# Main and tail phases rearranged: weight low-part subtraction moved from GpSimd to VectorE, row gathers issued alone on GpSimd, ticket scheme replaced by a turn count over three row buffers

A Trainium2 kernel in raw Bass, reviewed for correctness before it was run.

## The reference

~~~python
import math
import jax, jax.numpy as jnp
from jax import lax
import numpy as np
D_MODEL = 2048
BATCH = 1
SEQ = 512
DEPTH = 1
CHUNK = 64
Q_BLOCK = 128
HEAD_DIM = 128
N_FOX_HEADS = 8
N_SB_HEADS = 8
D_FOX = N_FOX_HEADS * HEAD_DIM
D_SB = N_SB_HEADS * HEAD_DIM
D_MIX = D_FOX + D_SB
D_IN = 4 * D_FOX + 3 * D_SB + N_FOX_HEADS
N_KEYS = 128
N_EXPERTS = N_KEYS * N_KEYS
PEER_HEADS = 8
PEER_TOPK = 16
PEER_DKEY = 256
PEER_HALF = PEER_DKEY // 2
PEER_TOK_BLOCK = 128
EPS = 1e-6
kernel_name = "fox_stickbreak_peer_hybrid_block"
def rmsnorm(x, g):
    xf = x.astype(jnp.float32)
    r = lax.rsqrt(jnp.mean(xf * xf, axis=-1, keepdims=True) + EPS)
    return (xf * r).astype(x.dtype) * g
def fox_block(q_blk, k_ctx, v_ctx, c_q, c_k, t0):
    logits = jnp.einsum('bhqd,bhkd->bhqk', q_blk, k_ctx,
                        preferred_element_type=jnp.float32) * (HEAD_DIM ** -0.5)
    logits = logits + c_q[..., :, None] - c_k[..., None, :]
    tq = t0 + jnp.arange(q_blk.shape[2])
    tk = jnp.arange(k_ctx.shape[2])
    mask = tk[None, :] <= tq[:, None]
    logits = jnp.where(mask, logits, -jnp.inf)
    p = jax.nn.softmax(logits, axis=-1)
    return jnp.einsum('bhqk,bhkd->bhqd', p.astype(v_ctx.dtype), v_ctx)
def stick_breaking_block(q_blk, k_ctx, v_ctx, t0):
    z = jnp.einsum('bhqd,bhkd->bhqk', q_blk, k_ctx,
                   preferred_element_type=jnp.float32) * (HEAD_DIM ** -0.5)
    tq = t0 + jnp.arange(q_blk.shape[2])
    tk = jnp.arange(k_ctx.shape[2])
    mask = tk[None, :] < tq[:, None]
    log_beta = jax.nn.log_sigmoid(z)
    log_1mb = jnp.where(mask, jax.nn.log_sigmoid(-z), 0.0)
    suffix = lax.cumsum(log_1mb, axis=3, reverse=True) - log_1mb
    a = jnp.where(mask, jnp.exp(log_beta + suffix), 0.0)
    return jnp.einsum('bhqk,bhkd->bhqd', a.astype(v_ctx.dtype), v_ctx)
def hybrid_mixer(xn, w_in, b_forget, q_norm_g, k_norm_g, w_out):
    B, S, _ = xn.shape
    proj = xn @ w_in
    def heads(t, n_heads):
        return t.reshape(B, S, n_heads, HEAD_DIM).transpose(0, 2, 1, 3)
    o = 0
    q_f = rmsnorm(heads(proj[..., o:o + D_FOX], N_FOX_HEADS), q_norm_g); o += D_FOX
    k_f = rmsnorm(heads(proj[..., o:o + D_FOX], N_FOX_HEADS), k_norm_g); o += D_FOX
    v_f = heads(proj[..., o:o + D_FOX], N_FOX_HEADS); o += D_FOX
    gate_f = jax.nn.sigmoid(proj[..., o:o + D_FOX]); o += D_FOX
    q_s = heads(proj[..., o:o + D_SB], N_SB_HEADS); o += D_SB
    k_s = heads(proj[..., o:o + D_SB], N_SB_HEADS); o += D_SB
    v_s = heads(proj[..., o:o + D_SB], N_SB_HEADS); o += D_SB
    f_logit = proj[..., o:o + N_FOX_HEADS].astype(jnp.float32) + b_forget
    log_f = jax.nn.log_sigmoid(f_logit)
    c = jnp.cumsum(log_f, axis=1).transpose(0, 2, 1)
    fox_out, sb_out = [], []
    for i in range(S // Q_BLOCK):
        t0 = i * Q_BLOCK
        end = t0 + Q_BLOCK
        fox_out.append(fox_block(q_f[:, :, t0:end], k_f[:, :, :end], v_f[:, :, :end],
                                 c[:, :, t0:end], c[:, :, :end], t0))
        sb_out.append(stick_breaking_block(q_s[:, :, t0:end], k_s[:, :, :end],
                                           v_s[:, :, :end], t0))
    fox = jnp.concatenate(fox_out, axis=2).transpose(0, 2, 1, 3).reshape(B, S, D_FOX)
    sb = jnp.concatenate(sb_out, axis=2).transpose(0, 2, 1, 3).reshape(B, S, D_SB)
    mixed = jnp.concatenate([fox * gate_f, sb], axis=-1)
    return mixed @ w_out
def peer_ffn(xn, w_pq, sub_keys, u, v):
    B, S, D = xn.shape
    T = B * S
    xt = xn.reshape(T, D)
    q = (xt @ w_pq).reshape(T, PEER_HEADS, 2, PEER_HALF)
    s = jnp.einsum('thcd,hcnd->thcn', q, sub_keys,
                   preferred_element_type=jnp.float32)
    s1, i1 = lax.top_k(s[:, :, 0], PEER_TOPK)
    s2, i2 = lax.top_k(s[:, :, 1], PEER_TOPK)
    cand = (s1[..., :, None] + s2[..., None, :]).reshape(T, PEER_HEADS, PEER_TOPK * PEER_TOPK)
    cidx = (i1[..., :, None] * N_KEYS + i2[..., None, :]).reshape(T, PEER_HEADS, PEER_TOPK * PEER_TOPK)
    top_s, pos = lax.top_k(cand, PEER_TOPK)
    idx = jnp.take_along_axis(cidx, pos, axis=-1)
    g = jax.nn.softmax(top_s, axis=-1).astype(xn.dtype)
    n_blk = T // PEER_TOK_BLOCK
    E = PEER_HEADS * PEER_TOPK
    def block(args):
        xb, ib, gb = args
        ub = u[ib]
        h = jax.nn.gelu(jnp.einsum('ted,td->te', ub, xb), approximate=False)
        vb = v[ib]
        return jnp.einsum('te,ted->td', gb * h, vb)
    out = lax.map(block, (xt.reshape(n_blk, PEER_TOK_BLOCK, D),
                          idx.reshape(n_blk, PEER_TOK_BLOCK, E),
                          g.reshape(n_blk, PEER_TOK_BLOCK, E)))
    return out.reshape(B, S, D)
def setup_inputs(seed: int = 0) -> dict:
    key = jax.random.key(seed)
    ks = jax.random.split(key, 14)
    f32 = jnp.float32
    nrm = lambda k, shape, scale: jax.random.normal(k, shape, f32) * scale
    return {
        "x": jax.random.normal(ks[0], (BATCH, SEQ, D_MODEL), f32),
        "attn_norm_g": 1.0 + nrm(ks[1], (DEPTH, D_MODEL), 0.02),
        "w_in": nrm(ks[2], (DEPTH, D_MODEL, D_IN), D_MODEL ** -0.5),
        "b_forget": 3.0 + nrm(ks[3], (DEPTH, N_FOX_HEADS), 0.5),
        "q_norm_g": 1.0 + nrm(ks[4], (DEPTH, HEAD_DIM), 0.02),
        "k_norm_g": 1.0 + nrm(ks[5], (DEPTH, HEAD_DIM), 0.02),
        "w_out": nrm(ks[6], (DEPTH, D_MIX, D_MODEL), D_MIX ** -0.5),
        "ffn_norm_g": 1.0 + nrm(ks[7], (DEPTH, D_MODEL), 0.02),
        "w_peer_q": nrm(ks[8], (DEPTH, D_MODEL, PEER_HEADS * PEER_DKEY), D_MODEL ** -0.5),
        "peer_sub_keys": nrm(ks[9], (DEPTH, PEER_HEADS, 2, N_KEYS, PEER_HALF), PEER_HALF ** -0.5),
        "peer_u": nrm(ks[10], (DEPTH, N_EXPERTS, D_MODEL), D_MODEL ** -0.5),
        "peer_v": nrm(ks[11], (DEPTH, N_EXPERTS, D_MODEL), PEER_HEADS ** -0.5),
    }
def reference(x, attn_norm_g, w_in, b_forget, q_norm_g, k_norm_g, w_out,
              ffn_norm_g, w_peer_q, peer_sub_keys, peer_u, peer_v):
    h = x
    for l in range(DEPTH):
        xn = rmsnorm(h, attn_norm_g[l])
        h = h + hybrid_mixer(xn, w_in[l], b_forget[l], q_norm_g[l], k_norm_g[l], w_out[l])
        hn = rmsnorm(h, ffn_norm_g[l])
        h = h + peer_ffn(hn, w_peer_q[l], peer_sub_keys[l], peer_u[l], peer_v[l])
    return h
_drawn_inputs = setup_inputs
def setup_inputs(seed=0):
    import zlib
    import numpy as np
    out = dict(_drawn_inputs(seed))
    spreads = {}
    factors = {'q_norm_g': 7.606, 'k_norm_g': 6.608}
    for name, (base, spread) in spreads.items():
        noise = np.random.default_rng([zlib.crc32(name.encode()), seed]).standard_normal(out[name].shape)
        drawn = base * np.exp(spread * noise) if base else spread * noise
        out[name] = __import__('jax').numpy.asarray(drawn.astype(out[name].dtype))
    for name, factor in factors.items():
        out[name] = (out[name] * factor).astype(out[name].dtype)
    return out
~~~

## The kernel before

This version passed the check below.

Parts that the change does not touch are left out, as marked.

~~~python
from contextlib import ExitStack
import concourse.bass as bass
from concourse import mybir
F32 = mybir.dt.float32
F32R = mybir.dt.float32r
BF16 = mybir.dt.bfloat16
U32 = mybir.dt.uint32
ALU = mybir.AluOpType
ACT = mybir.ActivationFunctionType
AX = mybir.AxisListType
P = 128
T = 512
D = 2048
TB = T // P
KC = D // P
HD = 128
NFOX = 8
NSB = 8
HEADS = NFOX + NSB
PH = 8
TOPK = 16
NKEYS = 128
GRP = 4
NGRP = NKEYS // GRP
CH = D // 512
LAG = 9
DB = TB - 1
TD = DB * P
NMAIN = NGRP - LAG
GT = 32
NGC = TD // GT
SLOTS = PH * TOPK
TILES0, TILES = 6, 10
GM = 5
GTAIL = (2, 1)
G_TAIL0 = GM * NMAIN
EPS = 1e-6
SCALE = float(HD) ** -0.5
LOWEST = -3.0e38
MASKED = -1.0e30
N_FOX = 1
N_SB = N_FOX + 4 * NFOX
N_OUT = N_SB + 3 * NSB
N_PQ = N_OUT + CH * (HEADS // 4)
N_PRO = N_PQ + 2 * PH
N_MAIN = N_PRO + GRP * LAG
N_TAIL = N_MAIN + 2 * GRP * NMAIN
N_END = N_TAIL + GRP * LAG
assert TILES0 + DB * TILES == GRP * LAG
assert G_TAIL0 + (LAG // 2) * sum(GTAIL) + 1 == SLOTS
M_PQ = N_OUT
M_PRO = M_PQ + 2 * PH
M_MAIN = M_PRO + GRP * LAG
MAIN_BUF = (0, 1, 2, 0, 1, 2, 0, 1, 2, 1)
TAIL_BUF = (0, 1, 2, 0, 1, 2)
MAIN_BACK = (4, 2, 4, 3, 3, 3, 3, 3, 3, 2)
TAIL_BACK = (3, 2, 3, 3, 3, 3)
TICKETS = 4
TOPK_STEPS = 21
FOX_OFF = [P * i * (i + 1) // 2 for i in range(TB + 1)]
COL_OFF = [0]
for _j in range(TB):
    COL_OFF.append(COL_OFF[-1] + P * (TB - _j))
TRI = FOX_OFF[TB]
def build(nc, x, attn_g, w_in, b_forget, q_g, k_g, w_out, ffn_g, ffn_row, w_pq, sub_keys, u, v, u_rows,
          v_rows, out):
    ctx = ExitStack()
    with ctx:
        def sb(name, shape, dt=F32):
            return ctx.enter_context(nc.sbuf_tensor(name, shape, dt))
        def sem(name):
            return ctx.enter_context(nc.semaphore(name))
        score_dram = nc.dram_tensor("score_scratch", [TB, P, 2 * PH * NKEYS], F32, kind="Internal").ap()
        gate_dram = nc.dram_tensor("gate_scratch", [NGC, P, NKEYS * GT], F32, kind="Internal").ap()
        act_dram = nc.dram_tensor("act_scratch", [NKEYS, P, TD], F32, kind="Internal").ap()
# ... lines 76 to 145 left out
        banks = [ctx.enter_context(nc.psum_tensor(f"bank{b}", [P, 512], F32)) for b in range(8)]
        gemm_bank = [banks[4], banks[5]]
        CHUNK_BANKS = [[banks[6], banks[7], banks[4], banks[5]], banks[0:4]]
        GATE_BANKS = [banks[6], banks[7], banks[3], banks[1]]
        DENSE_BANKS = [[banks[6], banks[7], banks[3]], banks[0:3]]
# ... lines 151 to 231 left out
        def load(sp, k, src, i=0, stride=0):
# ... lines 233 to 235 left out
            else:
                sp.wait_ge(lo_done, k - 1 + stride * i)
            sp.dma_start(raw[s][:], src).then_inc(raw_loaded[s], 16)
        def split_hi(act, k, i=0, stride=0):
            s = k % 2
            act.wait_ge(raw_loaded[s], 16 * (k // 2 + 1) + 8 * stride * i)
            if not (isinstance(i, int) and k + stride * i < 2):
                act.wait_ge(unit_done, k - 1 + stride * i)
            nc.scalar.activation(wh[s][:], raw[s][:], ACT.Copy).then_inc(hi_done, 1)
        def split_lo(pool, k, i=0, stride=0):
            s = k % 2
            pool.wait_ge(hi_done, k + 1 + stride * i)
            nc.gpsimd.tensor_tensor(wl[s][:], raw[s][:], wh[s][:].bitcast(F32),
                                    ALU.subtract).then_inc(lo_done, 1)
        def gemm(pe, k, m, i=0, stride=0, mstride=0, width=T, between=None):
            s, b = k % 2, m % 2
            w_h = wh[s][:].rearrange("p (c e) -> p c e", e=P)
            w_l = wl[s][:].rearrange("p (c e) -> p c e", e=P)
            pe.wait_ge(lo_done, k + 1 + stride * i)
            if not (isinstance(i, int) and m + mstride * i < 2):
                pe.wait_ge(freed[b], m // 2 + (mstride // 2) * i)
            dst = gemm_bank[b][:, 0:width]
            for c in range(KC):
# ... lines 259 to 262 left out
                if c == KC - 1:
                    last.then_inc(unit_done, 1)
                if between is not None and c % 2 == 1:
                    between(c // 2)
        def chunk_unit(pe, k, set_, first, final, a_hi, a_lo, prev, i=0, stride=0):
            s = k % 2
            w_h = wh[s][:].rearrange("p (e n) -> p e n", e=GRP)
            w_l = wl[s][:].rearrange("p (e n) -> p e n", e=GRP)
            pe.wait_ge(lo_done, k + 1 + stride * i)
            for e in range(GRP):
                for tb, bank in enumerate(set_):
# ... lines 274 to 283 left out
            mm.then_inc(unit_done, 1)
        def add_chunk(dve, k, done, c, set_, i=0, stride=0, dstride=0):
            for tb, bank in enumerate(set_):
                if tb < len(set_) - 1:
# ... lines 288 to 320 left out
        def norm_dve(dve, z):
# ... lines 322 to 340 left out
            def rest(n):
                g, a, tb = 16 * z + n, n % 4, n // 4
                dve.wait_ge(xh_done, g + 1)
                nc.vector.tensor_tensor(
                    xl[:, 4 * a:4 * a + 4, tb * P:(tb + 1) * P],
                    scaled[g % 2].rearrange("p (c t) -> p c t", c=4),
                    xh[:, 4 * a:4 * a + 4, tb * P:(tb + 1) * P].bitcast(F32),
                    ALU.subtract).then_inc(xl_done, 1)
            scale_rows(0)
            scale_rows(1)
# ... lines 351 to 360 left out
                for a in range(4):
                    g = 16 * z + 4 * tb + a
                    if tb >= 2:
                        pe.wait_ge(gained, g - 7)
                    bank = banks[(4 * tb + a) % 8]
                    for j in range(4):
                        c = 4 * a + j
                        mm = nc.tensor.transpose(bank[:, j * P:(j + 1) * P],
                                                 rows[tb % 2][:, c * P:(c + 1) * P], ident[:])
                    mm.then_inc(turned, 1)
        def zero(n):
            return isinstance(n, int) and n <= 0
        def in_main(j, g=0, ahead=0):
            b = MAIN_BUF[j]
            per = MAIN_BUF.count(b)
            return (g * len(MAIN_BUF) + (len(MAIN_BUF) * ahead + j), b,
                    g * per + (per * ahead + MAIN_BUF[:j].count(b) + 1), MAIN_BACK[j])
        def in_tail(j, i=0, ahead=0):
            b = TAIL_BUF[j]
            per = TAIL_BUF.count(b)
            return (i * len(TAIL_BUF) + (2 * G_TAIL0 + len(TAIL_BUF) * ahead + j), b,
                    i * per + (MAIN_BUF.count(b) * NMAIN + per * ahead + TAIL_BUF[:j].count(b) + 1), TAIL_BACK[j])
        def wait_from(eng, s, n):
            if not zero(n):
                eng.wait_ge(s, n)
        def evacuated(eng, m, i=0, ms=0):
            eng.wait_ge(freed[m % 2], m // 2 + 1 + (ms // 2) * i)
        def fox_at(buf, i):
            return buf[:, FOX_OFF[i]:FOX_OFF[i + 1]]
        def col_at(buf, j):
            return buf[:, COL_OFF[j]:COL_OFF[j + 1]]
        def mixed_at(h):
            if isinstance(h, int):
                return mixed[:, h * T:(h + 1) * T]
            return mixed[:, bass.ds(h * T, T)]
        @block.sync
        def _(sp):
# ... lines 398 to 423 left out
            sp.dma_start(keysT, sub_keys).then_inc(keys_loaded, 16)
            def store_scores(j0, i=0):
                j = j0 + 2 * i
                sp.wait_ge(score_out, j + 1)
                sp.dma_start(score_dram_j[j], s_out[j0 % 2].rearrange("p (b n) -> p b n", b=TB)
                             ).then_inc(score_stored[j0 % 2], 16)
            load(sp, N_PQ + 2, w_pq[2])
            with sp.Fori(0, 6) as i:
# ... lines 432 to 437 left out
            store_scores(13)
            load(sp, N_PRO + 1, u[1])
            store_scores(14)
            store_scores(15)
            def store_h(et, m, slot, i=0, ms=0):
                evacuated(sp, m, i, ms)
                sp.dma_start(act_dram[et], h_out[slot]).then_inc(h_stored[slot], 16)
            for s in range(2):
                sp.wait_ge(score_stored[s], 16 * PH)
            sp.sem_inc(gate_stored, 16)
            for s in range(2):
                sp.sem_inc(h_stored[s], 16)
            sp.sem_inc(gather_used, TICKETS)
            sp.wait_ge(xtok_done, 1)
            sp.dma_start(s_cur, score_dram[TB - 1]).then_inc(cur_loaded, 16)
            for k in range(TILES0):
                load(sp, N_PRO + k + 2, u[k + 2])
                if k:
                    store_h(k - 1, M_PRO + k - 1, (k - 1) % 2)
            sp.wait_ge(topk_step, TOPK_STEPS)
            sp.dma_start(s_cur, score_dram[0]).then_inc(cur_loaded, 16)
            with sp.Fori(0, DB) as t:
                for j in range(TILES):
                    k = TILES0 + j
                    load(sp, N_PRO + k + 2, u[t * TILES + (k + 2)], t, TILES)
# ... lines 463 to 466 left out
                    if j >= TILES - 4:
                        q = j - (TILES - 4)
                        sp.wait_ge(gate_out, t * 32 + (8 * q + 8 + len(GATE_BANKS)))
                        sp.dma_start(gate_dram[t * 4 + q], gate_piece).then_inc(gate_stored, 16)
            k = TILES0 + DB * TILES - 1
# ... lines 472 to 484 left out
            load_group(0)
            def main_sp(g, last):
                for k in range(8):
                    kk = k + 2
# ... lines 489 to 502 left out
                    if k == 5:
                        load_gates(g + 1)
            with sp.Fori(0, NMAIN - 1) as g:
                main_sp(g, False)
            main_sp(NMAIN - 1, True)
            def tail_sp(i, r):
                sp.wait_ge(w_lo, i * 8 + 4 * (NMAIN + r + 1))
                load_group(i * 2 + (NMAIN + 1 + r))
                for c in range(CH):
                    load(sp, N_TAIL + 4 * r + c + 2, v[i * 8 + (4 * NMAIN + 4 * r + c + 2)], i, 8)
            with sp.Fori(0, LAG // 2) as i:
                tail_sp(i, 0)
                tail_sp(i, 1)
            for n in range(2, CH):
                load(sp, N_END - CH + n, v[CH * NGRP - CH + n])
            out_t = out.rearrange("(b p) d -> p b d", p=P)
            for c in range(CH):
                sp.wait_ge(chunk_out, 24 + 3 * (4 * (NGRP - 1) + c + 1))
                sp.dma_start(out_t[:, 0:DB, c * 512:(c + 1) * 512],
                             acc[:, 0:DB, c * 512:(c + 1) * 512]).then_inc(y_stored, 16)
            sp.wait_ge(gather_used, TICKETS + 2 * SLOTS)
            sp.dma_start(out_t[:, DB, :], acc[:, DB, :]).then_inc(y_stored, 16)
            sp.wait_ge(y_stored, 16 * (CH + 1))
        @block.gpsimd
        def _(pool):
            nc.gpsimd.memset(ones[:], 1.0)
            nc.gpsimd.memset(neg_ones, -1.0)
            nc.gpsimd.memset(ident[:], 0.0)
            nc.gpsimd.memset(fox_mask, 0.0)
            nc.gpsimd.memset(eps[:], EPS)
            nc.gpsimd.memset(cl, 0.0)
            nc.gpsimd.memset(cr, 0.0).then_inc(const_base, 1)
            pool.wait_ge(const_base, 1)
            nc.gpsimd.memset(cl[32:40], -1.0)
            nc.gpsimd.memset(cr[0:PH], 1.0).then_inc(const_base, 1)
            pool.wait_ge(const_base, 2)
            nc.gpsimd.iota(iota128[:], [[1, P]], base=0, channel_multiplier=0,
                           allow_small_or_imprecise_dtypes=True)
            nc.gpsimd.iota(iota16[:], [[1, TOPK]], base=0, channel_multiplier=0,
                           allow_small_or_imprecise_dtypes=True)
            nc.gpsimd.affine_select(out=neg_tri, in_=neg_ones, compare_op=ALU.is_ge, fill=0.0,
                                    base=0, pattern=[[-1, P]], channel_multiplier=1)
            nc.gpsimd.affine_select(out=strict, in_=ones[:], compare_op=ALU.is_gt, fill=0.0,
                                    base=0, pattern=[[1, P]], channel_multiplier=-1)
            nc.gpsimd.affine_select(out=sb_mask, in_=fox_mask, compare_op=ALU.is_gt, fill=MASKED,
                                    base=0, pattern=[[1, P]], channel_multiplier=-1)
            nc.gpsimd.affine_select(out=ident[:], in_=ident[:], compare_op=ALU.not_equal, fill=1.0,
                                    base=0, pattern=[[-1, P]], channel_multiplier=1).then_inc(const_base, 1)
            pool.wait_ge(const_base, 3)
            nc.gpsimd.affine_select(out=fox_mask, in_=fox_mask, compare_op=ALU.is_ge, fill=MASKED,
                                    base=0, pattern=[[-1, P]], channel_multiplier=1)
            nc.gpsimd.tensor_copy(ident_b, ident[:]).then_inc(const_ready, 1)
            with pool.Fori(0, N_PRO // 2) as i:
                split_lo(pool, 0, i, 2)
                split_lo(pool, 1, i, 2)
            split_lo(pool, N_PRO - 1)
            split_lo(pool, N_PRO)
            with pool.Fori(0, (N_MAIN - N_PRO) // 2) as i:
                split_lo(pool, N_PRO + 1, i, 2)
                split_lo(pool, N_PRO + 2, i, 2)
            def gather(table, slot, place):
                q, b, _, back = place
                pool.wait_ge(gather_used, q + (TICKETS + 1 - back))
                nc.gpsimd.indirect_dma_start(
                    out=rows_g[b], out_offset=None, in_=table,
                    in_offset=bass.IndirectOffsetOnAxis(ap=g_idx[:, slot:slot + 1], axis=0)
                ).then_inc(gathered[b], 16)
            def group_gathers(s0, ns, place):
                def issue(j):
                    gather(u_rows if j < ns else v_rows, s0 + j % ns, place(j))
                return issue
            pool.wait_ge(gate_stored, 16 * NGC + 16)
            pool.wait_ge(chosen_done, 1)
            first = group_gathers(0, GM, in_main)
            first(0)
            def main_pool(g, nxt):
                mine = group_gathers(GM * g, GM, lambda j: in_main(j, g))
                for k in range(8):
                    split_lo(pool, N_MAIN + k + 1, g, 8)
                    for j in ((1, 2), (3,), (4,), (5, 6), (7,), (8,), (9,), ())[k]:
                        mine(j)
                nxt(0)
            for g in range(NMAIN - 1):
                main_pool(g, group_gathers(GM * (g + 1), GM, lambda j, g=g: in_main(j, g, 1)))
            main_pool(NMAIN - 1, group_gathers(G_TAIL0, GTAIL[0], in_tail))
            def tail_pool(i, nxt):
                even = group_gathers(G_TAIL0 + 3 * i, GTAIL[0], lambda j: in_tail(j, i))
                odd = group_gathers(G_TAIL0 + 3 * i + GTAIL[0], GTAIL[1], lambda j: in_tail(4 + j, i))
                for c in range(CH):
                    split_lo(pool, N_TAIL + c + 1, i, 8)
                    if c < CH - 1:
                        even(c + 1)
                odd(0)
                split_lo(pool, N_TAIL + CH + 1, i, 8)
                odd(1)
                for c in range(1, CH):
                    split_lo(pool, N_TAIL + CH + c + 1, i, 8)
                nxt(0)
            for i in range(LAG // 2 - 1):
                tail_pool(i, group_gathers(G_TAIL0 + 3 * (i + 1), GTAIL[0], lambda j, i=i: in_tail(j, i, 1)))
            final = group_gathers(SLOTS - 1, 1, lambda j: in_tail(j, LAG // 2))
            tail_pool(LAG // 2 - 1, final)
            split_lo(pool, N_END - 3)
            final(1)
            split_lo(pool, N_END - 2)
            split_lo(pool, N_END - 1)
        @block.scalar
        def _(act):
            act.wait_ge(const_ready, 1)
            act.wait_ge(x_loaded, 16 * TB)
            norm_act(act, 0)
            def forget_act():
                evacuated(act, 0)
                nc.scalar.activation(ftmp, flog, ACT.Abs).then_inc(act_step, 1)
                act.wait_ge(act_step, 1)
                nc.scalar.activation(ftmp, ftmp, ACT.Exp, scale=-1.0).then_inc(act_step, 1)
                act.wait_ge(act_step, 2)
                nc.scalar.activation(ftmp, ftmp, ACT.Ln, bias=ones[0:PH, 0:1]).then_inc(act_step, 1)
# ... lines 621 to 717 left out
            def query_out(k, m, i=0):
                act.wait_ge(unit_done, k + 1 + 2 * i)
                nc.scalar.activation(qp[(m - M_PQ) % 2], gemm_bank[m % 2][:],
                                     ACT.Copy).then_inc(freed[m % 2], 1)
            def query_slot(j, i, first):
                if not first:
                    act.wait_ge(score_done, 2 * i + j - 1)
# ... lines 725 to 730 left out
            with act.Fori(1, PH) as i:
                for j in (0, 1):
                    split_hi(act, N_PQ + j + 1, i, 2)
                    query_slot(j, i, False)
            def gelu_act(k, m, slot, et, i=0, ks=0, ets=0):
                act.wait_ge(unit_done, k + 1 + ks * i)
                act.wait_ge(h_stored[slot], 16 + 8 * (et - slot) + 8 * ets * i)
                nc.scalar.activation(h_out[slot], gemm_bank[m % 2][:, 0:TD], ACT.Gelu).then_inc(freed[m % 2], 1)
            def weight_exp(n):
                act.wait_ge(diff_done, n)
# ... lines 741 to 746 left out
            with act.Fori(0, DB) as t:
                for j in range(TILES):
# ... lines 749 to 753 left out
                    if j >= TILES - 4:
                        q = j - (TILES - 4)
                        act.wait_ge(gate_stored, t * 64 + 16 * (q + 1))
                        for b in range(8 * q, 8 * q + 8):
                            act.wait_ge(gate_done, t * 32 + b + 3)
                            nc.scalar.activation(
                                gate_piece.rearrange("p (i t) -> p t i", t=GT)[:, 4 * (b % 8):4 * (b % 8) + 4],
                                GATE_BANKS[b % 4][:].rearrange("p (t i) -> p t i", t=4),
                                ACT.Copy).then_inc(gate_out, 1)
            et = GRP * LAG - 1
            gelu_act(N_MAIN - 1, M_MAIN - 1, et % 2, et)
            def dots_gelu(ns, q, i=0, qs=0):
                act.wait_ge(gather_used, TICKETS + q + qs * i)
                nc.scalar.activation(dots[:, 0:ns], dots[:, 0:ns], ACT.Gelu).then_inc(dots_act, 1)
            def tail_w_act(i, r, first=False):
                if not first:
                    act.wait_ge(unit_done, i * 8 + (N_TAIL + 4 * (r - 1)))
                for j in range(GRP):
                    act.wait_ge(w_gated, i * 8 + (NMAIN + r) * 4 + j + 1)
                    nc.scalar.activation(xh[:, 4 * (r % 2) + j, 0:TD], h_grp[:, j * TD:(j + 1) * TD],
                                         ACT.Copy).then_inc(w_hi, 1)
            def main_act(g, last):
                for k in range(8):
                    if 1 <= k <= 4:
                        gelu_act(N_MAIN + k - 1, M_MAIN + k - 1, (GRP * LAG + k - 1) % 2, GRP * LAG + k - 1,
                                 g, 8, 4)
                    split_hi(act, N_MAIN + k + 1, g, 8)
                    for j in range(2 * k, 2 * k + 2) if k < 2 else ():
                        act.wait_ge(w_gated, g * 4 + j + 1)
                        if j == 0:
                            act.wait_ge(unit_done, g * 8 + N_MAIN)
                        nc.scalar.activation(gh[:, j * TD:(j + 1) * TD], h_grp[:, j * TD:(j + 1) * TD],
                                             ACT.Copy).then_inc(w_hi, 1)
                    if k == 4:
                        dots_gelu(GM, GM, g, 2 * GM)
                    if last and k == 5:
                        act.wait_ge(unit_done, N_TAIL - 4)
                        tail_w_act(0, 0, True)
            with act.Fori(0, NMAIN - 1) as g:
# ... lines 793 to 807 left out
        def _(dve):
# ... lines 809 to 816 left out
            def max_dve(p):
                for i in range(TB):
                    dve.wait_ge(logits_done, p * 4 + i + 1)
                    nc.vector.tensor_reduce(fox_stat[:, i:i + 1], banks[i][:, 0:(i + 1) * P], AX.X, ALU.max,
                                            negate=True).then_inc(nmax_done, 1)
            def prob_dve(p):
                for i in range(TB):
# ... lines 824 to 826 left out
                for i in range(TB):
                    dve.wait_ge(rsum_inv, p * 4 + i + 1)
                    nc.vector.tensor_scalar(fox_at(prob, i), fox_at(prob, i), fox_stat[:, 8 + i:9 + i],
                                            None, ALU.mult).then_inc(prob_done, 1)
            def vtok_dve(a):
                dve.wait_ge(vt_done, a + 1)
# ... lines 833 to 837 left out
            def gate_dve(p):
                dve.wait_ge(freed[0], p * 2 + 3)
                nc.vector.tensor_scalar(gT, gT, 1.0, None, ALU.add).then_inc(gate_step, 1)
                dve.wait_ge(gate_step, p * 2 + 1)
                nc.vector.reciprocal(gT, gT).then_inc(gate_step, 1)
# ... lines 843 to 845 left out
            def decay_dve(h):
                wait_from(dve, logits_done, h * 4)
                pick = sel[:, h:h + 1] if isinstance(h, int) else sel[:, bass.ds(h, 1)]
                nc.vector.tensor_scalar(cl[0:PH], csum, pick, None, ALU.mult)
                nc.vector.tensor_scalar(cr[32:32 + PH], csum, pick, None, ALU.mult).then_inc(c_ready, 1)
            def rms_dve(h):
                for c, buf in enumerate((q_sq, k_sq)):
                    dve.wait_ge(rms_done, h * 2 + c + 1)
                    nc.vector.reciprocal(buf, buf).then_inc(rinv_done, 1)
                for c, (buf, src, dst) in enumerate(((q_sq, q_raw, qn), (k_sq, k_raw, kn))):
                    dve.wait_ge(rinv_done, h * 2 + c + 1)
                    nc.vector.scalar_tensor_tensor(out=dst, in0=src, scalar=qk_gain[:, 2 - c:3 - c], in1=buf,
                                                   op0=ALU.mult, op1=ALU.mult).then_inc(qk_normed, 1)
            def fox_dve(h, p):
# ... lines 860 to 873 left out
                else:
                    dve.wait_ge(act_step, 3)
                    nc.vector.scalar_tensor_tensor(out=flog, in0=flog, scalar=0.0, in1=ftmp, op0=ALU.min,
                                                   op1=ALU.subtract).then_inc(dve_step, 1)
                    dve.wait_ge(dve_step, 1)
                    nc.vector.tensor_tensor_scan(csum, cr[0:PH], flog, 0.0, ALU.mult,
# ... lines 880 to 921 left out
            def mix_rest(k):
                dve.wait_ge(mix_hi, k + 1)
                nc.vector.tensor_tensor(xl[:, 4 * k:4 * k + 4, :].rearrange("p a b -> p (a b)"),
                                        mixed[:, k * D:(k + 1) * D],
                                        xh[:, 4 * k:4 * k + 4, :].rearrange("p a b -> p (a b)").bitcast(F32),
                                        ALU.subtract).then_inc(mix_lo, 1)
            mix_rest(0)
            mixed_dve(NSB - 1)
# ... lines 930 to 940 left out
            nc.vector.tensor_tensor(x_tok, rows[1], gain_row, ALU.mult).then_inc(xtok_done, 1)
            nc.vector.memset(stat[:, 13:14], 0.0).then_inc(gate_out, len(GATE_BANKS))
            nc.vector.memset(stat[:, 14:15], 0.0).then_inc(gate_done, 2)
            def score_out_dve(j, i=0):
# ... lines 945 to 950 left out
            with dve.Fori(1, PH) as i:
                score_out_dve(0, i)
                score_out_dve(1, i)
            def choice_dve(nth, t=None):
                count = [0]
                def step(ins):
                    count[0] += 1
                    ins.then_inc(topk_step, 1)
                    dve.wait_ge(topk_step, nth * TOPK_STEPS + count[0])
                halves = [(h, c) for h in range(PH) for c in range(2)]
                def s_of(h, c):
# ... lines 962 to 995 left out
                nc.vector.tensor_tensor(weight_h, best_h, best_h[:, :, 0:1].broadcast_to([P, PH, TOPK]),
                                        ALU.subtract).then_inc(diff_done, 1)
                nc.vector.tensor_scalar(pos2[:, 0:128], pos, 4, None, ALU.logical_shift_right)
                nc.vector.tensor_scalar(pos2[:, 128:256], pos, 15, None, ALU.bitwise_and)
# ... lines 1000 to 1030 left out
                for b in range(32):
# ... lines 1032 to 1036 left out
                    for j in range(4):
                        n = 4 * b + j
                        last = nc.vector.tensor_scalar(hot_gate[b % 2][:, j * P:(j + 1) * P], iota128[:],
                                                       slotT[:, 0, n:n + 1], slotT[:, 2, n:n + 1],
                                                       ALU.is_equal, ALU.mult)
                    last.then_inc(hot_done, 1)
                nc.vector.memset(stat[:, 15:16], 0.0).then_inc(chosen_done, 1)
            choice_dve(0)
            for t in range(DB):
                choice_dve(t + 1, t)
            def gate_mult(g):
                dve.wait_ge(grp_loaded, g * 32 + 32)
                for j in range(GRP):
                    mine = h_grp[:, j * TD:(j + 1) * TD].rearrange("p (c t) -> p c t", c=NGC)
                    nc.vector.tensor_tensor(
                        mine, mine, g_grp.rearrange("p (c e t) -> p c e t", c=NGC, e=GRP)[:, :, j, :],
                        ALU.mult).then_inc(w_gated, 1)
            def gate_rest(g, hi_of, lo_of):
                for j in range(GRP):
                    dve.wait_ge(w_hi, g * 4 + j + 1)
                    nc.vector.tensor_tensor(lo_of(j), h_grp[:, j * TD:(j + 1) * TD], hi_of(j).bitcast(F32),
                                            ALU.subtract).then_inc(w_lo, 1)
            def slots_of(buf, s0, ns, i, ss):
                s = i * ss + s0
                return buf[:, s:s + ns] if isinstance(s, int) else buf[:, bass.ds(s, ns)]
            def dot(j, place):
                q, b, filled, _ = place
                dve.wait_ge(gathered[b], filled * 16)
                nc.vector.tensor_tensor_reduce(out=rows_g[b], in0=rows_g[b], in1=x_tok, scale=1.0,
                                               scalar=0.0, op0=ALU.mult, op1=ALU.add,
                                               accum_out=dots[:, j:j + 1]).then_inc(gather_used, 1)
            def coefs(s0, ns, n, i=0, ss=0, gs=0):
                dve.wait_ge(dots_act, n + 1 + gs * i)
                nc.vector.tensor_tensor(dots[:, GM:GM + ns], dots[:, 0:ns], slots_of(g_wt, s0, ns, i, ss),
                                        ALU.mult).then_inc(coef_done, 1)
                dve.wait_ge(coef_done, n + 1 + gs * i)
            def add_row(j, place):
                q, b, filled, _ = place
                dve.wait_ge(gathered[b], filled * 16)
                dve.wait_ge(gather_used, q + TICKETS)
                nc.vector.scalar_tensor_tensor(out=acc[:, DB, :], in0=rows_g[b],
                                               scalar=dots[:, GM + j:GM + j + 1], in1=acc[:, DB, :],
                                               op0=ALU.mult, op1=ALU.add).then_inc(gather_used, 1)
            dve.wait_ge(chosen_done, 1)
            dve.wait_ge(gwt_done, 1)
            def tail_mult(i, r):
                gate_mult(i * 2 + (NMAIN + r))
            def tail_rest(i, r):
                b = 4 * (r % 2)
                gate_rest(i * 2 + (NMAIN + r), lambda j: xh[:, b + j, 0:TD], lambda j: xl[:, b + j, 0:TD])
            def main_dve(g, last):
                def d(j):
                    dot(j, in_main(j, g))
                def r(j):
                    add_row(j, in_main(GM + j, g))
                def chunk(c):
                    add_chunk(dve, N_MAIN + GRP + c, 12 + 2 * c, c, DENSE_BANKS[c % 2], g, 8, 8)
                gate_mult(g)
                d(0)
                gate_rest(g, lambda j: gh[:, j * TD:(j + 1) * TD], lambda j: gl[:, j * TD:(j + 1) * TD])
                for j in range(1, GM):
                    d(j)
                coefs(0, GM, 0, g, GM, 1)
                r(0)
                for c in range(CH):
                    if last and c == 1:
                        tail_mult(0, 0)
                    chunk(c)
                    if last and c == 1:
                        tail_rest(0, 0)
                    r(c + 1)
            with dve.Fori(0, NMAIN - 1) as g:
                main_dve(g, False)
            main_dve(NMAIN - 1, True)
            def tail_dve(i, r):
                ns, s0 = GTAIL[r], G_TAIL0 + r * GTAIL[0]
                j0 = 4 * r
                tail_mult(i, r + 1)
                for c in range(CH):
                    if c == 2:
                        coefs(s0, ns, NMAIN + r, i, 3, 2)
                    if 2 <= c < ns + 2:
                        add_row(c - 2, in_tail(j0 + ns + c - 2, i))
                    add_chunk(dve, N_TAIL + 4 * r + c, 12 + 8 * (NMAIN + r) + 2 * c, c, DENSE_BANKS[c % 2], i,
                              8, 16)
                    if c == 0:
                        dot(0, in_tail(j0, i))
                        tail_rest(i, r + 1)
                        if ns > 1:
                            dot(1, in_tail(j0 + 1, i))
            with dve.Fori(0, LAG // 2 - 1) as i:
                tail_dve(i, 0)
                tail_dve(i, 1)
            tail_dve(LAG // 2 - 1, 0)
            tail_dve(LAG // 2 - 1, 1)
            s0 = SLOTS - 1
            dot(0, in_tail(0, LAG // 2))
            for c in range(CH):
                if c == 2:
                    coefs(s0, 1, NGRP - 1)
                    add_row(0, in_tail(1, LAG // 2))
                add_chunk(dve, N_END - CH + c, 12 + 8 * (NGRP - 1) + 2 * c, c, DENSE_BANKS[c % 2])
        @block.tensor
        def _(pe):
            pe.wait_ge(const_ready, 1)
            norm_pe(pe, 0)
            pe.wait_ge(xl_done, 16)
            gemm(pe, 0, 0)
            def sumsq_pe(h):
                for c, buf in enumerate((q_sq, k_sq)):
                    pe.wait_ge(sq_done, h * 2 + c + 1)
                    if c == 0:
                        wait_from(pe, pt_out, h * 4)
                    nc.tensor.matmul(banks[c][:], ones[:], buf, start=True, stop=True).then_inc(ss_done, 1)
            def logits_pe(p):
                pe.wait_ge(qk_normed, p * 2 + 2)
                pe.wait_ge(c_ready, p + 1)
                for i in range(TB):
# ... lines 1155 to 1159 left out
                    nc.tensor.matmul(banks[i][:, qs], ident_b, fox_mask, start=False,
                                     stop=True).then_inc(logits_done, 1)
            def vturn_pe(a, k, i=0, stride=0):
                evacuated(pe, k, i, stride)
# ... lines 1164 to 1200 left out
            def z_pe(s, k, i=0):
# ... lines 1202 to 1207 left out
                for j in range(TB):
                    nc.tensor.matmul(banks[j][:, 0:(TB - j) * P], kn[:, j * P:(j + 1) * P], qn[:, j * P:T],
                                     start=True, stop=True).then_inc(zt_done, 1)
            def tri_pe(s):
                pe.wait_ge(sp_done, s * 8 + 8)
                for j in range(TB):
# ... lines 1214 to 1218 left out
                    nc.tensor.matmul(banks[j][:, 0:P], ident_b, sb_mask, start=False, stop=True,
                                     skip_group_check=True).then_inc(tri_done, 1)
            def stick_pair_pe(i, peeled):
                for r in range(2):
# ... lines 1223 to 1247 left out
            with pe.Fori(0, 2) as w:
                for r in range(2):
                    for q in range(4):
                        pe.wait_ge(mix_lo, q + 1)
                        chunk_unit(pe, N_OUT + 4 * r + q, CHUNK_BANKS[r], q == 0, q == 3,
                                   lambda e: xh[:, 4 * q + e, :], lambda e: xl[:, 4 * q + e, :],
                                   lambda tb: pe.wait_ge(chunk_out, w * 8 + 4 * r + tb + 1), w, 8)
            norm_pe(pe, 1)
            pe.wait_ge(xl_done, 32)
# ... lines 1257 to 1287 left out
            with pe.Fori(0, DB) as t:
                for j in range(TILES):
# ... lines 1290 to 1298 left out
                    gemm(pe, N_PRO + TILES0 + j, M_PRO + TILES0 + j, t, TILES, TILES, TD,
                         between if q >= 0 else None)
            pe.wait_ge(gate_out, DB * 32 + len(GATE_BANKS))
            def v_chunk(k, d, c, a_hi, a_lo, i, stride, dstride):
                chunk_unit(pe, k, DENSE_BANKS[c % 2], True, True, a_hi, a_lo,
                           lambda tb: pe.wait_ge(chunk_out, 19 + 3 * d + tb + 3 * dstride * i), i, stride)
            with pe.Fori(0, NMAIN) as g:
                for k in range(GRP):
# ... lines 1307 to 1311 left out
            def tail_pe(i, r):
                pe.wait_ge(w_lo, i * 8 + 4 * (NMAIN + r + 1))
                w = 4 * (r % 2)
                for c in range(CH):
# ... lines 1316 to 1321 left out
_INS = ["x", "attn_g", "w_in", "b_forget", "q_g", "k_g", "w_out", "ffn_g", "ffn_row", "w_pq",
        "sub_keys", "u", "v", "u_rows", "v_rows"]
def kernel(x, attn_norm_g, w_in, b_forget, q_norm_g, k_norm_g, w_out, ffn_norm_g, w_peer_q,
# ... lines 1325 to 1361 left out
    for name in _INS:
        a = np.ascontiguousarray(data[name])
        arrays[f"in_{name}"] = a
        args.append(nc.dram_tensor(f"in_{name}", a.shape, mybir.dt.from_np(a.dtype), kind="ExternalInput").ap())
    args.append(nc.dram_tensor("out_y", (T, D), F32, kind="ExternalOutput").ap())
# ... lines 1367 to 1371 left out
~~~

## The change

The change leaves GpSimd with nothing but indirect gathers after the prologue, so that each row gather starts as soon as one of three rotating buffers is free. The low-part subtraction `raw - wh` for the main and tail weight units moves into VectorE's instruction stream, placed between the dots, row additions and chunk additions. Every gathered row gets one global turn number from `turn_of`, which picks the buffer and the values of `gathered` and `gather_used`, so the tickets and per-phase buffer tables disappear. The VectorE main and tail loops are unrolled in Python.

~~~diff
--- before.py
+++ after.py
@@ -50,13 +50,15 @@
 assert G_TAIL0 + (LAG // 2) * sum(GTAIL) + 1 == SLOTS
 M_PQ = N_OUT
 M_PRO = M_PQ + 2 * PH
 M_MAIN = M_PRO + GRP * LAG
-MAIN_BUF = (0, 1, 2, 0, 1, 2, 0, 1, 2, 1)
-TAIL_BUF = (0, 1, 2, 0, 1, 2)
-MAIN_BACK = (4, 2, 4, 3, 3, 3, 3, 3, 3, 2)
-TAIL_BACK = (3, 2, 3, 3, 3, 3)
-TICKETS = 4
+ROW_BUFS = 3
+MAIN_SLOTS = [range(GM * g, GM * g + GM) for g in range(NMAIN)]
+TAIL_SLOTS = []
+for _r in range(LAG):
+    _s = TAIL_SLOTS[-1].stop if TAIL_SLOTS else G_TAIL0
+    TAIL_SLOTS.append(range(_s, _s + (GTAIL[_r % 2] if _r < LAG - 1 else 1)))
+GROUP_SLOTS = MAIN_SLOTS + TAIL_SLOTS
 TOPK_STEPS = 21
 FOX_OFF = [P * i * (i + 1) // 2 for i in range(TB + 1)]
 COL_OFF = [0]
 for _j in range(TB):
@@ -369,18 +371,10 @@
                                                  rows[tb % 2][:, c * P:(c + 1) * P], ident[:])
                     mm.then_inc(turned, 1)
         def zero(n):
             return isinstance(n, int) and n <= 0
-        def in_main(j, g=0, ahead=0):
-            b = MAIN_BUF[j]
-            per = MAIN_BUF.count(b)
-            return (g * len(MAIN_BUF) + (len(MAIN_BUF) * ahead + j), b,
-                    g * per + (per * ahead + MAIN_BUF[:j].count(b) + 1), MAIN_BACK[j])
-        def in_tail(j, i=0, ahead=0):
-            b = TAIL_BUF[j]
-            per = TAIL_BUF.count(b)
-            return (i * len(TAIL_BUF) + (2 * G_TAIL0 + len(TAIL_BUF) * ahead + j), b,
-                    i * per + (MAIN_BUF.count(b) * NMAIN + per * ahead + TAIL_BUF[:j].count(b) + 1), TAIL_BACK[j])
+        def turn_of(r, j, second):
+            return 2 * GROUP_SLOTS[r].start + second * len(GROUP_SLOTS[r]) + j
         def wait_from(eng, s, n):
             if not zero(n):
                 eng.wait_ge(s, n)
         def evacuated(eng, m, i=0, ms=0):
@@ -446,9 +440,8 @@
                 sp.wait_ge(score_stored[s], 16 * PH)
             sp.sem_inc(gate_stored, 16)
             for s in range(2):
                 sp.sem_inc(h_stored[s], 16)
-            sp.sem_inc(gather_used, TICKETS)
             sp.wait_ge(xtok_done, 1)
             sp.dma_start(s_cur, score_dram[TB - 1]).then_inc(cur_loaded, 16)
             for k in range(TILES0):
                 load(sp, N_PRO + k + 2, u[k + 2])
@@ -519,9 +512,9 @@
             for c in range(CH):
                 sp.wait_ge(chunk_out, 24 + 3 * (4 * (NGRP - 1) + c + 1))
                 sp.dma_start(out_t[:, 0:DB, c * 512:(c + 1) * 512],
                              acc[:, 0:DB, c * 512:(c + 1) * 512]).then_inc(y_stored, 16)
-            sp.wait_ge(gather_used, TICKETS + 2 * SLOTS)
+            sp.wait_ge(gather_used, 2 * SLOTS)
             sp.dma_start(out_t[:, DB, :], acc[:, DB, :]).then_inc(y_stored, 16)
             sp.wait_ge(y_stored, 16 * (CH + 1))
         @block.gpsimd
         def _(pool):
@@ -559,54 +552,22 @@
             split_lo(pool, N_PRO)
             with pool.Fori(0, (N_MAIN - N_PRO) // 2) as i:
                 split_lo(pool, N_PRO + 1, i, 2)
                 split_lo(pool, N_PRO + 2, i, 2)
-            def gather(table, slot, place):
-                q, b, _, back = place
-                pool.wait_ge(gather_used, q + (TICKETS + 1 - back))
-                nc.gpsimd.indirect_dma_start(
-                    out=rows_g[b], out_offset=None, in_=table,
-                    in_offset=bass.IndirectOffsetOnAxis(ap=g_idx[:, slot:slot + 1], axis=0)
-                ).then_inc(gathered[b], 16)
-            def group_gathers(s0, ns, place):
-                def issue(j):
-                    gather(u_rows if j < ns else v_rows, s0 + j % ns, place(j))
-                return issue
             pool.wait_ge(gate_stored, 16 * NGC + 16)
             pool.wait_ge(chosen_done, 1)
-            first = group_gathers(0, GM, in_main)
-            first(0)
-            def main_pool(g, nxt):
-                mine = group_gathers(GM * g, GM, lambda j: in_main(j, g))
-                for k in range(8):
-                    split_lo(pool, N_MAIN + k + 1, g, 8)
-                    for j in ((1, 2), (3,), (4,), (5, 6), (7,), (8,), (9,), ())[k]:
-                        mine(j)
-                nxt(0)
-            for g in range(NMAIN - 1):
-                main_pool(g, group_gathers(GM * (g + 1), GM, lambda j, g=g: in_main(j, g, 1)))
-            main_pool(NMAIN - 1, group_gathers(G_TAIL0, GTAIL[0], in_tail))
-            def tail_pool(i, nxt):
-                even = group_gathers(G_TAIL0 + 3 * i, GTAIL[0], lambda j: in_tail(j, i))
-                odd = group_gathers(G_TAIL0 + 3 * i + GTAIL[0], GTAIL[1], lambda j: in_tail(4 + j, i))
-                for c in range(CH):
-                    split_lo(pool, N_TAIL + c + 1, i, 8)
-                    if c < CH - 1:
-                        even(c + 1)
-                odd(0)
-                split_lo(pool, N_TAIL + CH + 1, i, 8)
-                odd(1)
-                for c in range(1, CH):
-                    split_lo(pool, N_TAIL + CH + c + 1, i, 8)
-                nxt(0)
-            for i in range(LAG // 2 - 1):
-                tail_pool(i, group_gathers(G_TAIL0 + 3 * (i + 1), GTAIL[0], lambda j, i=i: in_tail(j, i, 1)))
-            final = group_gathers(SLOTS - 1, 1, lambda j: in_tail(j, LAG // 2))
-            tail_pool(LAG // 2 - 1, final)
-            split_lo(pool, N_END - 3)
-            final(1)
-            split_lo(pool, N_END - 2)
-            split_lo(pool, N_END - 1)
+            def gather(table, slot, n):
+                if n >= ROW_BUFS:
+                    pool.wait_ge(gather_used, n - ROW_BUFS + 1)
+                nc.gpsimd.indirect_dma_start(
+                    out=rows_g[n % ROW_BUFS], out_offset=None, in_=table,
+                    in_offset=bass.IndirectOffsetOnAxis(ap=g_idx[:, slot:slot + 1], axis=0)
+                ).then_inc(gathered[n % ROW_BUFS], 16)
+            for r in range(NGRP):
+                for j, slot in enumerate(GROUP_SLOTS[r]):
+                    gather(u_rows, slot, turn_of(r, j, False))
+                for j, slot in enumerate(GROUP_SLOTS[r]):
+                    gather(v_rows, slot, turn_of(r, j, True))
         @block.scalar
         def _(act):
             act.wait_ge(const_ready, 1)
             act.wait_ge(x_loaded, 16 * TB)
@@ -762,9 +723,9 @@
                                 ACT.Copy).then_inc(gate_out, 1)
             et = GRP * LAG - 1
             gelu_act(N_MAIN - 1, M_MAIN - 1, et % 2, et)
             def dots_gelu(ns, q, i=0, qs=0):
-                act.wait_ge(gather_used, TICKETS + q + qs * i)
+                act.wait_ge(gather_used, q + qs * i)
                 nc.scalar.activation(dots[:, 0:ns], dots[:, 0:ns], ACT.Gelu).then_inc(dots_act, 1)
             def tail_w_act(i, r, first=False):
                 if not first:
                     act.wait_ge(unit_done, i * 8 + (N_TAIL + 4 * (r - 1)))
@@ -1055,88 +1016,110 @@
                 for j in range(GRP):
                     dve.wait_ge(w_hi, g * 4 + j + 1)
                     nc.vector.tensor_tensor(lo_of(j), h_grp[:, j * TD:(j + 1) * TD], hi_of(j).bitcast(F32),
                                             ALU.subtract).then_inc(w_lo, 1)
-            def slots_of(buf, s0, ns, i, ss):
-                s = i * ss + s0
-                return buf[:, s:s + ns] if isinstance(s, int) else buf[:, bass.ds(s, ns)]
-            def dot(j, place):
-                q, b, filled, _ = place
-                dve.wait_ge(gathered[b], filled * 16)
+            def lo(k):
+                dve.wait_ge(hi_done, k + 1)
+                nc.vector.tensor_tensor(wl[k % 2][:], raw[k % 2][:], wh[k % 2][:].bitcast(F32),
+                                        ALU.subtract).then_inc(lo_done, 1)
+            def dot(r, j):
+                n = turn_of(r, j, False)
+                b = n % ROW_BUFS
+                dve.wait_ge(gathered[b], 16 * (n // ROW_BUFS + 1))
                 nc.vector.tensor_tensor_reduce(out=rows_g[b], in0=rows_g[b], in1=x_tok, scale=1.0,
                                                scalar=0.0, op0=ALU.mult, op1=ALU.add,
                                                accum_out=dots[:, j:j + 1]).then_inc(gather_used, 1)
-            def coefs(s0, ns, n, i=0, ss=0, gs=0):
-                dve.wait_ge(dots_act, n + 1 + gs * i)
-                nc.vector.tensor_tensor(dots[:, GM:GM + ns], dots[:, 0:ns], slots_of(g_wt, s0, ns, i, ss),
+            def coefs(r):
+                slots_r = GROUP_SLOTS[r]
+                ns = len(slots_r)
+                dve.wait_ge(dots_act, r + 1)
+                nc.vector.tensor_tensor(dots[:, GM:GM + ns], dots[:, 0:ns], g_wt[:, slots_r.start:slots_r.stop],
                                         ALU.mult).then_inc(coef_done, 1)
-                dve.wait_ge(coef_done, n + 1 + gs * i)
-            def add_row(j, place):
-                q, b, filled, _ = place
-                dve.wait_ge(gathered[b], filled * 16)
-                dve.wait_ge(gather_used, q + TICKETS)
+            def add_row(r, j):
+                n = turn_of(r, j, True)
+                b = n % ROW_BUFS
+                dve.wait_ge(gathered[b], 16 * (n // ROW_BUFS + 1))
+                if j == 0:
+                    dve.wait_ge(coef_done, r + 1)
+                if n:
+                    dve.wait_ge(gather_used, n)
                 nc.vector.scalar_tensor_tensor(out=acc[:, DB, :], in0=rows_g[b],
                                                scalar=dots[:, GM + j:GM + j + 1], in1=acc[:, DB, :],
                                                op0=ALU.mult, op1=ALU.add).then_inc(gather_used, 1)
             dve.wait_ge(chosen_done, 1)
             dve.wait_ge(gwt_done, 1)
-            def tail_mult(i, r):
-                gate_mult(i * 2 + (NMAIN + r))
-            def tail_rest(i, r):
+            def main_chunk(g, c):
+                add_chunk(dve, N_MAIN + 8 * g + GRP + c, 12 + 8 * g + 2 * c, c, DENSE_BANKS[c % 2])
+            def main_lo(g, k):
+                lo(N_MAIN + 8 * g + k)
+            def main_rest(g):
+                gate_rest(g, lambda j: gh[:, j * TD:(j + 1) * TD], lambda j: gl[:, j * TD:(j + 1) * TD])
+            def tail_rest(r):
                 b = 4 * (r % 2)
-                gate_rest(i * 2 + (NMAIN + r), lambda j: xh[:, b + j, 0:TD], lambda j: xl[:, b + j, 0:TD])
-            def main_dve(g, last):
-                def d(j):
-                    dot(j, in_main(j, g))
-                def r(j):
-                    add_row(j, in_main(GM + j, g))
-                def chunk(c):
-                    add_chunk(dve, N_MAIN + GRP + c, 12 + 2 * c, c, DENSE_BANKS[c % 2], g, 8, 8)
+                gate_rest(NMAIN + r, lambda j: xh[:, b + j, 0:TD], lambda j: xl[:, b + j, 0:TD])
+            for g in range(NMAIN):
+                if g:
+                    main_chunk(g - 1, 3)
+                main_lo(g, 1)
+                if g:
+                    add_row(g - 1, 4)
                 gate_mult(g)
-                d(0)
-                gate_rest(g, lambda j: gh[:, j * TD:(j + 1) * TD], lambda j: gl[:, j * TD:(j + 1) * TD])
-                for j in range(1, GM):
-                    d(j)
-                coefs(0, GM, 0, g, GM, 1)
-                r(0)
-                for c in range(CH):
-                    if last and c == 1:
-                        tail_mult(0, 0)
-                    chunk(c)
-                    if last and c == 1:
-                        tail_rest(0, 0)
-                    r(c + 1)
-            with dve.Fori(0, NMAIN - 1) as g:
-                main_dve(g, False)
-            main_dve(NMAIN - 1, True)
-            def tail_dve(i, r):
-                ns, s0 = GTAIL[r], G_TAIL0 + r * GTAIL[0]
-                j0 = 4 * r
-                tail_mult(i, r + 1)
-                for c in range(CH):
-                    if c == 2:
-                        coefs(s0, ns, NMAIN + r, i, 3, 2)
-                    if 2 <= c < ns + 2:
-                        add_row(c - 2, in_tail(j0 + ns + c - 2, i))
-                    add_chunk(dve, N_TAIL + 4 * r + c, 12 + 8 * (NMAIN + r) + 2 * c, c, DENSE_BANKS[c % 2], i,
-                              8, 16)
-                    if c == 0:
-                        dot(0, in_tail(j0, i))
-                        tail_rest(i, r + 1)
-                        if ns > 1:
-                            dot(1, in_tail(j0 + 1, i))
-            with dve.Fori(0, LAG // 2 - 1) as i:
-                tail_dve(i, 0)
-                tail_dve(i, 1)
-            tail_dve(LAG // 2 - 1, 0)
-            tail_dve(LAG // 2 - 1, 1)
-            s0 = SLOTS - 1
-            dot(0, in_tail(0, LAG // 2))
-            for c in range(CH):
-                if c == 2:
-                    coefs(s0, 1, NGRP - 1)
-                    add_row(0, in_tail(1, LAG // 2))
-                add_chunk(dve, N_END - CH + c, 12 + 8 * (NGRP - 1) + 2 * c, c, DENSE_BANKS[c % 2])
+                main_lo(g, 2)
+                main_rest(g)
+                dot(g, 0)
+                main_lo(g, 3)
+                dot(g, 1)
+                dot(g, 2)
+                main_lo(g, 4)
+                dot(g, 3)
+                dot(g, 4)
+                main_lo(g, 5)
+                coefs(g)
+                add_row(g, 0)
+                main_chunk(g, 0)
+                main_lo(g, 6)
+                add_row(g, 1)
+                if g == NMAIN - 1:
+                    gate_mult(NMAIN)
+                main_chunk(g, 1)
+                main_lo(g, 7)
+                if g == NMAIN - 1:
+                    tail_rest(0)
+                add_row(g, 2)
+                main_chunk(g, 2)
+                main_lo(g, 8)
+                add_row(g, 3)
+            def tail_chunk(r, c):
+                add_chunk(dve, N_TAIL + 4 * r + c, 12 + 8 * (NMAIN + r) + 2 * c, c, DENSE_BANKS[c % 2])
+            for r in range(LAG):
+                gr = NMAIN + r
+                ns = len(GROUP_SLOTS[gr])
+                if r:
+                    tail_chunk(r - 1, 3)
+                else:
+                    main_chunk(NMAIN - 1, 3)
+                lo(N_TAIL + 4 * r + 1)
+                if r == 0:
+                    add_row(NMAIN - 1, 4)
+                if r < LAG - 1:
+                    gate_mult(gr + 1)
+                tail_chunk(r, 0)
+                lo(N_TAIL + 4 * r + 2)
+                dot(gr, 0)
+                if r < LAG - 1:
+                    tail_rest(r + 1)
+                tail_chunk(r, 1)
+                lo(N_TAIL + 4 * r + 3)
+                if ns > 1:
+                    dot(gr, 1)
+                coefs(gr)
+                add_row(gr, 0)
+                tail_chunk(r, 2)
+                if r < LAG - 1:
+                    lo(N_TAIL + 4 * r + 4)
+                if ns > 1:
+                    add_row(gr, 1)
+            tail_chunk(LAG - 1, 3)
         @block.tensor
         def _(pe):
             pe.wait_ge(const_ready, 1)
             norm_pe(pe, 0)
~~~

## The check

The check is the build for the chip, then a run in the instruction-level simulator with its race detector on. The run must end, and the outputs must be finite and agree with the reference within bounds. The ways it can end:

A. it passes
B. a data race: two accesses to the same memory (SBUF, PSUM or DRAM) that nothing orders, a PSUM bank conflict among them
C. a semaphore race: a wait that different increments can meet, or an increment or clear that is not ordered with a wait and can change what the wait sees
D. deadlock or hang: instructions wait on each other for ever, whether the build finds the cycle, the simulator stops, or the run times out
E. NaN or inf turns up in an output or on the way
F. wrong values: finite, but they differ from the reference by more than the check allows
G. a read of memory that was never written or still holds another tile's data, or an access out of bounds
H. the build refuses the kernel: no space, an operand or instruction that the hardware rules do not allow, or a check of the builder such as low-precision accumulation
I. the chip stops the program with an error

## The review, before the run

**Units covered.** N_PRO=89, N_MAIN=125, N_TAIL=309, N_END=345. GpSimd now subtracts units 0..87, 88, 89 and 90..125. VectorE takes 126..133+8g, up to 309, then 310..341, then 342..344. No unit is missed or done twice.

**`lo_done` at the hand-over (least trusted).** This semaphore used to be raised by GpSimd alone. Now GpSimd raises it 126 times and VectorE continues. The new `lo(k)` waits only on `dve.wait_ge(hi_done, k + 1)`.
- The first VectorE call is `main_lo(0, 1)`, unit 126, which needs `hi_done >= 127`.
- ScalarE's `split_hi(126)` needs `unit_done >= 125`, meaning unit 124 is finished, plus the load of unit 126.
- That load waits for `lo_done >= 125`, which is GpSimd's unit 124.
- Nothing visible in this chain includes GpSimd's `split_lo` of unit 125. `chosen_done` comes from VectorE, and no visible GpSimd instruction raises `gwt_done`. The first wait on `gathered` comes after `main_lo(0, 2)`.

So increment 126 can come from GpSimd's unit 125 or from VectorE's unit 126. TensorE's gemm of unit 125 waits for `lo_done >= 126`, and so does SP's load of unit 127. If VectorE came first, TensorE would read `wl[1]` while GpSimd was still writing it, and SP could overwrite `raw[1]`. In time GpSimd very likely wins, since it needs only unit 123 finished. That is timing, not order. From unit 127 on, `split_hi` needs unit 125 finished, so if GpSimd's unit 125 met TensorE's wait for `lo_done >= 126`, only the first hand-over is open. A `dve.wait_ge(lo_done, N_MAIN + 1)` before the first `lo` would close it.

**`wl`, `raw`, `wh` otherwise.** `lo(k)` overwrites `wl[k%2]` only after `split_hi(k)`, which waited for unit k-2. SP reloads `raw` after `lo(k-2)`. Safe.

**Row buffers.** Turns run 0..255. Group r uses its dots and then its additions, and VectorE's order matches, with `add_row(g-1, 4)` before `dot(g, 0)`. Gather n waits for `gather_used >= n-2`, which is turn n-3 done in the same buffer. `gathered[b]` is awaited at 16*(n//3+1). Tail numbers match the old ones: 230 for the first, 254 and 255 for the last. `dots_gelu` only drops the tickets. SP's final wait is 256. Safe.

**First three gathers.** They now start together after `gate_stored >= 208`. That wait transitively covers the gate stores, ScalarE copies, gate matmuls and VectorE one-hots, so scratch sharing the row buffers should be finished.

**`dots`, coefficients, `acc`.** `add_row` with j=0 waits for `coef_done`. Later additions wait for `gather_used >= n`, which covers the previous write of `acc[:, DB, :]`. The next `coefs` depends on ScalarE, which waited for later dots. Safe.

**Deadlock, main.** ScalarE's k=0 copies wait on `gate_mult(g)`, which follows `main_lo(g,1)`, whose `split_hi` is already issued. Dots 0..4 precede `main_lo(g,5)`, and `dots_gelu` follows `split_hi` of +5. In the last group, `gate_mult(NMAIN)` precedes `main_lo(g,7)`, and `tail_w_act` sits before `split_hi` of +7. These orders close.

**Deadlock, tail.** ScalarE's tail order is not shown. `dot(gr, 1)` now follows `lo(N_TAIL+4r+3)`. A two-slot `dots_gelu` placed before that unit's `split_hi` would be a cycle. Likewise `tail_w_act(r+1)` must not precede `split_hi` of +1. The old placement of `coefs` before chunk 2 suggests a workable order, but this stays open.

**Numerics, shapes, build.** The same fp32 subtraction runs on VectorE, as the existing `gate_rest` does. Slot ranges sum to 115+12+1=128. `add_chunk` receives the same absolute counts as before.

A: 24%, B: 5%, C: 53%, D: 13%, E: 1%, F: 1%, G: 1%, H: 2%, I: 0%

Forecast: C

## The result

The version failed with a semaphore race.

~~~text
SemaphoreRace: DVE (I-4915) increments semaphore 107:lo_done from 126 to 127 and is not ordered after PE (I-12101)'s wait for it >= 126, which can be met by Pool (I-868) (incremented it to 126) and also by this update: on hardware the wait may pass after either.
~~~

## The repair

A later version passed the same check. Against the failing version:

~~~diff
--- before.py
+++ after.py
@@ -1050,18 +1050,19 @@
             def main_chunk(g, c):
                 add_chunk(dve, N_MAIN + 8 * g + GRP + c, 12 + 8 * g + 2 * c, c, DENSE_BANKS[c % 2])
             def main_lo(g, k):
                 lo(N_MAIN + 8 * g + k)
             def main_rest(g):
                 gate_rest(g, lambda j: gh[:, j * TD:(j + 1) * TD], lambda j: gl[:, j * TD:(j + 1) * TD])
             def tail_rest(r):
                 b = 4 * (r % 2)
                 gate_rest(NMAIN + r, lambda j: xh[:, b + j, 0:TD], lambda j: xl[:, b + j, 0:TD])
+            dve.wait_ge(lo_done, N_MAIN + 1)
             for g in range(NMAIN):
                 if g:
                     main_chunk(g - 1, 3)
                 main_lo(g, 1)
                 if g:
                     add_row(g - 1, 4)
                 gate_mult(g)
                 main_lo(g, 2)
                 main_rest(g)
~~~

## Why

**The lines.** Before the change only GpSimd raised `lo_done`, in unit order. The change lets VectorE raise it too, through the new `lo(k)`:

`dve.wait_ge(hi_done, k + 1)` followed by `ALU.subtract).then_inc(lo_done, 1)`.

This waits for ScalarE's high part of the same unit. It does not wait for the previous unit's increment of `lo_done`, which at the hand-over belongs to another engine.

**The counts.** The constants give N_PRO = 89 and N_MAIN = 125. GpSimd's first loop does units 0 to 87, two single calls do 88 and 89, and the second loop runs 18 trips for units 90 to 125. That is 126 increments. The last is unit 125, in the last trip: 89 + 2 + 2·17.

VectorE's first is `main_lo(0, 1)`, unit 126. It is the update "from 126 to 127" in the message. The waiter follows from `pe.wait_ge(lo_done, k + 1 + stride * i)`: the value 126 is unit 125, the first unit of the main phase.

**Why nothing orders them.**
- VectorE's unit 126 needs `hi_done >= 127`.
- ScalarE's `split_hi` of unit 126 waits for its load and for `unit_done >= 125`, so for TensorE's unit 124.
- SP's load of unit 126 waits for `lo_done >= 125`, so for GpSimd's unit 124.
- GpSimd's unit 125 needs only `hi_done >= 126`, and no printed line makes VectorE wait for it.

With `lo_done` at 125, either GpSimd's unit 125 or VectorE's unit 126 can raise it to 126. TensorE's wait for unit 125 can pass on either. In the simulated run GpSimd came first, since the message has Pool raising the count to 126. The checker objects because this order was not enforced.

Where GpSimd has met that wait, the gap does not recur from unit 127 on. `split_hi` of unit 127 needs `unit_done >= 126`, so TensorE has already passed its wait for unit 125. All later increments come from VectorE, in program order.

**The repair.** It adds one line, `dve.wait_ge(lo_done, N_MAIN + 1)`, before the unrolled main loop. GpSimd makes exactly 126 increments and VectorE has made none yet, so only GpSimd can meet that wait. VectorE's first increment therefore comes after GpSimd's last, and `lo_done >= 126` now always means that GpSimd's unit 125 is complete.

This is a cure rather than a silencing. It adds the missing order between two producers, and it protects the data that TensorE's wait stands for. It costs one wait in total.

**What has nothing to do with it.** The repaired version differs only in that line and passes. So the turn numbers, the three row buffers, the removed tickets, the unrolled schedule and the tail order of ScalarE against VectorE are not at fault under this check.

**Not settled.** The message reports one race and names TensorE's wait. SP's load of unit 127 also waits for `lo_done >= 126` (`k - 1`) and had the same ambiguity by the code, but no message shows it. How often VectorE would really win is not measured. A separate semaphore for VectorE's increments, with TensorE's and SP's waits for the low parts of unit 126 and later switched to it, should also work (not run).

## On a chip

Yes, it could: if VectorE's unit 126 finished before GpSimd's unit 125, TensorE could read `wl[1]` before GpSimd had finished writing it, and SP could reload `raw[1]` under GpSimd's read, giving wrong values without an error. This rests on the code and on the Trainium skill's page "Trainium Architecture — The Big Picture", which says the engines run in parallel and synchronize only through semaphores. GpSimd's unit 125 can start earlier, so the bad order may be rare; no chip run is shown.

## The review in hindsight

The review was right in both letter and cause. The deciding step was to treat `lo_done` as a semaphore whose producer changes, count GpSimd's increments to 126, and walk back what VectorE's first `lo` depends on: "So increment 126 can come from GpSimd's unit 125 or from VectorE's unit 126."

It then kept time apart from order: "That is timing, not order." GpSimd did come first in the simulated run, and the checker still refused the version.

It also argued that only the first hand-over is open, and proposed `dve.wait_ge(lo_done, N_MAIN + 1)`, which is the line the repair adds. Its main rival among the failures, a deadlock in the tail, depended on ScalarE lines that are left out; the passing repaired run closes it.

## What to carry to other kernels

When a change moves part of a semaphore's increments to another engine, find the last increment of the old producer and the first of the new one, and look for a wait that orders them. A wait on the new producer's inputs may not be enough if the old producer's last step is a different consumer of the same stage. Here no chain existed, and one wait on the counter itself at the hand-over, for the old producer's final count, gave the order; with such a wait, check that no other increment can meet it and that the old producer's last step does not itself wait on the new producer. A simulated run in which the old producer happens to finish first does not prove it.
